# A change to a kernel

A Trainium2 kernel in raw Bass. Each change is traced through the code before it is run; then its result is given, and at the end why.

## The inputs

From the reference program:

~~~python
D_MODEL = 1024
BATCH = 1
SEQ = 256
DEPTH = 1
HEAD_DIM = 64
MOBA_HEADS = 8
MOBA_WIDTH = MOBA_HEADS * HEAD_DIM
MOBA_BLOCK = 256
MOBA_TOPK = 3
MOBA_Q_CHUNK = 16
DIFF_HEADS = 4
DIFF_QK_DIM = HEAD_DIM
DIFF_V_DIM = 2 * HEAD_DIM
DIFF_WIDTH = DIFF_HEADS * DIFF_V_DIM
MIX_WIDTH = MOBA_WIDTH + DIFF_WIDTH
IN_SPLITS = (MOBA_WIDTH, MOBA_WIDTH, MOBA_WIDTH,
             DIFF_HEADS * 2 * DIFF_QK_DIM, DIFF_HEADS * 2 * DIFF_QK_DIM, DIFF_WIDTH)
IN_COLS = sum(IN_SPLITS)
ATTN_Q_BLOCK = 128
ROPE_THETA = 10000.0
EPS = 1e-6
NEG_INF = -1e30
PEER_HEADS = 8
PEER_NKEYS = 128
PEER_EXPERTS = PEER_NKEYS * PEER_NKEYS
PEER_DK = 256
PEER_HALF = PEER_DK // 2
PEER_TOPK = 16
PEER_TOK_CHUNK = 128
MEM_LEN = 256
N_BRANCH = 3
MIX_W = D_MODEL // 2
CONV_K = 3
SB_HEADS = 8
SB_HEAD_DIM = MIX_W // SB_HEADS
SB_BLOCK = 128
RET_HEADS = 4
RET_HEAD_DIM = MIX_W // RET_HEADS
RET_CHUNK = 128
XA_HEADS = 4
XA_HEAD_DIM = D_MODEL // XA_HEADS
D_FF = 4 * D_MODEL
ROPE_BASE = 10000.0
def setup_inputs(seed=0):
    out = dict(first_inputs(seed))
    for name, value in second_inputs(seed + 1).items():
        if name != "x":
            out[name + "_2"] = value
    return out
def setup_inputs(seed=0):
    import zlib
    import numpy as np
    out = dict(_drawn_inputs(seed))
    spreads = {}
    factors = {'attn_norm': 3.49,
     'q_norm_moba': 6.968,
     'k_norm_moba': 8.0,
     'q_norm_diff': 8.0,
     'k_norm_diff': 8.0,
     'lambda_k1': 183.936,
     'lambda_q2': 7.039,
     'lambda_k2': 8.0,
     'moba_out_gain': 7.491,
     'diff_out_gain': 8.0,
     'ffn_norm': 8.0,
     'norm_mix_g_2': 3.257,
     'b_gate_2': 8.0,
     'conv_b_2': 7.764,
     'ret_norm_g_2': 8.0,
     'norm_xa_g_2': 8.0,
     'norm_mem_g_2': 8.0,
     'norm_mlp_g_2': 16.607,
     'final_g_2': 21.632,
     'lambda_q1': 64.0}
    for name, (base, spread) in spreads.items():
        noise = np.random.default_rng([zlib.crc32(name.encode()), seed]).standard_normal(out[name].shape)
        drawn = base * np.exp(spread * noise) if base else spread * noise
        out[name] = __import__('jax').numpy.asarray(drawn.astype(out[name].dtype))
    for name, factor in factors.items():
        out[name] = (out[name] * factor).astype(out[name].dtype)
    return out
~~~

## The kernel

This version passes the check below. Parts that the changes do not touch are left out, as marked.

~~~python
from contextlib import ExitStack
import numpy as np
import concourse.bass as bass
from concourse import mybir
F32 = mybir.dt.float32
F32R = mybir.dt.float32r
U32 = mybir.dt.uint32
ALU = mybir.AluOpType
ACT = mybir.ActivationFunctionType
AX = mybir.AxisListType.X
P = 128
D = 1024
KT = D // P
T = 256
TT = T // P
EPS = 1e-6
NEG = -1e30
LAMBDA_INIT = 0.2
RING = 4
# ... lines 20 to 29 stand in the diff
N_CHUNKS = 0
for _name, _n in STREAM:
    FIRST[_name] = N_CHUNKS
# ... lines 33 to 49 left out
for _name, _n in [("cos", 256), ("sin", 256), ("decay", 4 * SC), ("mask", SC), ("tri", 128), ("ones", 128)]:
    C3[_name] = (_c, _n)
# ... lines 52 to 64 stand in the diff
        for g in range(4):
            add((name, "hT", g))
# ... lines 67 to 71 left out
    def transposed(name, n, first):
        for c in range(n):
            add((name, c), first + 2 * c + 1)
# ... lines 75 to 78 left out
        for half in range(2):
            add(("qkT", g, half))
    for step in range(12 + 4):
# ... lines 82 to 91 left out
    for keys, _, _ in memory_work(16):
        for key, chunk in keys:
            add(key, chunk)
    for g in range(4):
# ... lines 96 to 111 stand in the diff
    for w in range(2):
# ... lines 113 to 148 left out
    norm("mlp")
    transposed("mlp_up", 16, FIRST["mlp_up"])
# ... lines 151 to 157 stand in the diff
DVE_CHUNKS = [FIRST["w_in"] + 4 * g + 7 for g in range(4)]
# ... lines 159 to 170 left out
def split_order():
    keys = []
    for name in ("attn", "mem", "mixT", "ffn", "mix", "reT", "sbT", "xa", "xo_h", "mlp"):
        if name in NORMS:
            keys += [(name, "hT", g) for g in range(4)]
# ... lines 176 to 182 stand in the diff
        def S(name):
            if name not in sems:
                sems[name] = ctx.enter_context(nc.semaphore(name))
            return sems[name]
        start = -(-nc.sbuf_base // 32) * 32
        place = [0]
        def tensor_at(name, shape, dtype, off):
            return nc.alloc_sbuf_tensor_at(name, [P] + shape, dtype, offset=start + 4 * off)
        def tensor(name, shape, dtype=F32):
            off = place[0]
            place[0] += -(-int(np.prod(shape)) // 8) * 8
            assert start + 4 * place[0] <= nc.sbuf_usable_end
            return tensor_at(name, shape, dtype, off)
        ring = tensor("ring", [RING, CHUNK])
        w_hi = tensor("w_hi", [RING, CHUNK], F32R)
        w_lo = tensor("w_lo", [RING, CHUNK], F32R)
        hT_at = place[0]
        hT_hi = tensor("hT_hi", [KT, T], F32R)
        hT_lo = tensor("hT_lo", [KT, T], F32R)
# ... lines 202 to 211 stand in the diff
        hid_hl = tensor_at("hidden_hl", [2, 32, T], F32R, arena_at + 16384)
# ... lines 213 to 225 stand in the diff
        used = [0]
        def stats(n):
            used[0] += n
            assert used[0] <= 512
            return stat[:, used[0] - n:used[0]]
        def tiles(ap, t=TT):
            return ap.rearrange("p (t n) -> p t n", t=t)
        ident = con("ident")
# ... lines 234 to 237 left out
        hT = [(hT_hi[:, k, :], hT_lo[:, k, :]) for k in range(KT)]
        xn = tiles(A(0, 2048))
# ... lines 240 to 253 left out
        hd_rs = [stats(16) for _ in range(4)]
        nmax, psums, prec = stats(32), stats(32), stats(32)
# ... lines 256 to 282 stand in the diff
        nat2 = [rq, rk, sv, rv, rg]
# ... lines 284 to 307 left out
        def open_bank(pe, key):
            n = at[key][0]
            if n >= 8:
                pe.wait_ge(bank_evacuated[n % 8], n // 8)
            return banks[n % 8]
        def take(eng, key):
            n, chunk, results, _ = at[key]
            if chunk is None:
                eng.wait_ge(result_done, results)
            else:
                eng.wait_ge(chunk_done, chunk + 1)
            return banks[n % 8]
        def evac_sem(key):
            return bank_evacuated[at[key][0] % 8]
# ... lines 322 to 327 stand in the diff
            def mark(self, ins):
                ins.then_inc(self.sem, 1)
                self.n += 1
            def sync(self):
                if self.n:
                    self.eng.wait_ge(self.sem, self.n)
            def link(self, ins):
                self.mark(ins)
                self.sync()
        split_at = split_order()
        def nat_keys(name):
            if name == "y":
                return [(("y", t, half), t, slice(512 * half, 512 * half + 512))
                        for t in range(TT) for half in range(2)]
            return [((name, n, t), t, slice(512 * n, 512 * n + 512)) for n in range(2) for t in range(TT)]
# ... lines 343 to 363 left out
        def _(pe):
            def weight(c, cols):
                return w_hi[:, c % RING, cols], w_lo[:, c % RING, cols]
            def wait_weight(c):
                pe.wait_ge(S("lo_made"), c + 1)
            def product(out_, stationary, moving, start, stop):
                pe.matmul(out_, stationary[0], moving[0], start=start, stop=False)
                pe.matmul(out_, stationary[0], moving[1], start=False, stop=False)
                return pe.matmul(out_, stationary[1], moving[0], start=False, stop=stop)
# ... lines 373 to 396 left out
            def transposed_into(out_, c, ready=None):
                for k in range(KT):
                    if ready and k % 2 == 0:
                        ready(k // 2)
                    mm = product(out_, weight(c, slice(k * P, (k + 1) * P)), h_(k), k == 0, k == KT - 1)
                mm.then_inc(chunk_done, 1)
            def transposed(name, pair, ready=None):
                bank = open_bank(pe, (name, pair))
                for j in range(2):
                    c = FIRST[name] + 2 * pair + j
                    wait_weight(c)
                    transposed_into(bank[:, j * T:(j + 1) * T], c, ready if j == 0 else None)
            def turn(key, parts):
                bank = open_bank(pe, key)
                for i, part in enumerate(parts):
                    mm = pe.transpose(bank[:, i * P:(i + 1) * P], part, ident)
                mm.then_inc(result_done, 1)
# ... lines 414 to 424 left out
            def normed(name):
                return lambda g: wait_evacuated(pe, (name, "hT", g))
# ... lines 427 to 486 left out
            for g in range(4):
                turn(("mixT", g), [att[:, t, k * P:(k + 1) * P] for k in (2 * g, 2 * g + 1) for t in range(TT)])
            for n in range(2):
# ... lines 490 to 566 stand in the diff
            for c in range(4):
                transposed("in_sqk", c)
            for w in range(2):
                pe.wait_ge(S("ret_roped"), w + 1)
                src = tiles((rqr, rkr)[w])
# ... lines 572 to 576 left out
            def score_T(key, kT_, qT_):
                bank = open_bank(pe, key)
                pe.matmul(bank[:, 0:T], kT_[:, 0:P], qT_, start=True, stop=True)
                pe.matmul(bank[:, T:SC], kT_[:, P:T], qT_[:, P:T], start=True, stop=True)\
                  .then_inc(result_done, 1)
# ... lines 582 to 682 left out
        def _(act):
            own = Own(act, "act_own")
            made = [0]
            def hi_parts(last):
                while made[0] <= min(last, N_CHUNKS - 1):
                    c = made[0]
                    act.wait_ge(slot_loaded[c % RING], 16 * (c // RING + 1))
                    if c >= RING:
                        act.wait_ge(chunk_done, c - RING + 1)
                    nc.scalar.activation(w_hi[:, c % RING, :], ring[:, c % RING, :], ACT.Copy)\
                      .then_inc(S("hi_made"), 1)
                    made[0] += 1
            def hi_before(key):
                last = at[key][3]
                hi_parts(last + RING - 1 if last >= 0 else 1)
            def copy_out(key, dst, scale=1.0, n=512, last=True, src=None):
                hi_before(key)
                bank = take(act, key)
                ins = nc.scalar.activation(dst, bank[:, 0:n] if src is None else src(bank), ACT.Copy, scale=scale)
                if last:
                    ins.then_inc(evac_sem(key), 1)
            def split_hi(key, dsts, gains=None):
                hi_before(key)
                bank = take(act, key)
                for i, dst in enumerate(dsts):
# ... lines 708 to 714 stand in the diff
                            act.wait_ge(S(f"x_loaded{t}"), 16)
                        nc.scalar.activation(junk[:, t, :], src[:, t, :], ACT.Square,
                                             accum_out=ss[name][:, 0, t:t + 1]).then_inc(S("sumsq"), 1)
                    return
# ... lines 719 to 724 stand in the diff
                            wait_evacuated(act, key)
                    cols = slice(512 * n, 512 * n + 512)
                    nc.scalar.activation(junk[:, t, cols], src[:, t, cols], ACT.Square,
                                         accum_out=ss[name][:, n, t:t + 1]).then_inc(S("sumsq"), 1)
# ... lines 729 to 732 left out
            act.dma_start(c1[:, :], c1_in).then_inc(S("c1_loaded"), 16)
# ... lines 734 to 737 left out
            nc.scalar.activation(lam[:, 2:4], lam[:, 0:2], ACT.Exp).then_inc(S("lam_exp"), 1)
            for n in range(6):
                for t in range(TT):
                    hi_before(("w_in", n, t))
                    bank = take(act, ("w_in", n, t))
                    if n < 4:
                        nc.scalar.activation(sq1[n][:, t * 512:(t + 1) * 512], bank[:, :], ACT.Square)\
                          .then_inc(S("squares"), 1)
# ... lines 746 to 779 left out
            nc.scalar.activation(xn, att, ACT.Square).then_inc(S("att_squares"), 1)
            memory_out(16)
            act.wait_ge(S("head_gain"), 1)
            for g in range(4):
                ks = (2 * g, 2 * g + 1)
                split_hi(("mixT", g), [hT[k] for k in ks], [ghead[:, k:k + 1] for k in ks])
            sumsq("ffn", xs, xn)
# ... lines 787 to 846 stand in the diff
# ... lines 847 to 854 left out
            for q in range(2):
# ... lines 856 to 859 left out
                nc.scalar.activation(e, e, ACT.Ln, bias=1.0).then_inc(S("log_ready"), 1)
# ... lines 861 to 905 left out
                ins.then_inc(evac_sem(("xs", h)), 1)
# ... lines 907 to 925 left out
        def _(pool):
# ... lines 927 to 948 left out
            def lo_part(slot, c):
                pool.wait_ge(S("hi_made"), c + 1)
                nc.gpsimd.tensor_tensor(w_lo[:, slot, :], ring[:, slot, :], w_hi[:, slot, :].bitcast(F32),
                                        ALU.subtract).then_inc(S("lo_made"), 1)
            def lo_parts(last):
                last = min(last, N_CHUNKS - 1)
                while made[0] <= last:
# ... lines 956 to 961 left out
                    elif made[0] in DVE_CHUNKS:
                        pool.wait_ge(S("lo_by_dve"), DVE_CHUNKS.index(made[0]) + 1)
                        nc.gpsimd.memset(lo_mark, 0.0).then_inc(S("lo_made"), 1)
                        made[0] += 1
                    else:
# ... lines 967 to 973 stand in the diff
# ... lines 974 to 978 left out
# ... lines 979 to 1007 stand in the diff
            for name in ("xa", "mlp", "final"):
                norm(name)
        @block.vector
        def _(dve):
            own = Own(dve, "dve_own")
            v = nc.vector
            def split_lo(key, dsts, gains=None):
                bank = take(dve, key)
                dve.wait_ge(S("split_hi"), split_at[key])
                for i, dst in enumerate(dsts):
                    b = bank[:, i * T:(i + 1) * T]
                    if gains is None:
                        ins = v.tensor_tensor(dst[1], b, dst[0].bitcast(F32), ALU.subtract)
                    else:
                        ins = v.scalar_tensor_tensor(dst[1], b, gains[i], dst[0].bitcast(F32), ALU.mult, ALU.subtract)
                ins.then_inc(evac_sem(key), 1)
            def scaled(name, t, src, dst):
                dve.wait_ge(S("rstd"), 2 * seq[name] + t + 1)
                v.tensor_scalar(dst[:, t, :], src[:, t, :], rstd[name][:, t:t + 1], None, ALU.mult)\
                 .then_inc(S("xn_ready"), 1)
# ... lines 1028 to 1031 left out
            def norm(name, src, dst, gcol):
                for t in range(TT):
                    scaled(name, t, src, dst)
                norm_low(name, gcol)
            def add(key, t, cols):
                v.tensor_tensor(xs[:, t, cols], xs[:, t, cols], take(dve, key)[:, :], ALU.add)\
                 .then_inc(evac_sem(key), 1)
# ... lines 1039 to 1107 left out
            for step in range(12 + 2):
# ... lines 1109 to 1135 left out
                if step >= 2:
# ... lines 1137 to 1145 left out
                    ins.then_inc(evac_sem(("pv", u)), 1)
# ... lines 1147 to 1161 left out
            for g in range(4):
                ks = (2 * g, 2 * g + 1)
# ... lines 1164 to 1169 stand in the diff
                own.sync()
# ... lines 1171 to 1262 stand in the diff
            sin = o_c3["sin"].rearrange("p (t n) -> p t n", t=TT)
# ... lines 1264 to 1394 left out
                v.scalar_tensor_tensor(y_out[:, t, :], xs[:, t, :], rstd["final"][:, t:t + 1], fgain,
                                       ALU.mult, ALU.mult).then_inc(S("y_ready"), 1)
# ... lines 1397 to 1403 left out
    cols = CHUNK * P // k
    w = w.reshape(k // P, P, n // cols, cols)
    return w.transpose(2, 1, 0, 3).reshape(-1, P, CHUNK)
def rows(vec):
    return np.broadcast_to(np.asarray(vec).reshape(1, -1), (P, np.asarray(vec).size))
# ... lines 1409 to 1420 left out
    diag = np.where(i[None, :] <= i[:, None], f(0), f(NEG))
# ... lines 1422 to 1433 left out
def kernel(**inputs):
# ... lines 1435 to 1438 left out
    w_in, w_in_2 = a["w_in"][0], a["w_in_2"][0]
    h = 512
# ... lines 1441 to 1454 stand in the diff
        "in_gate": transposed_chunks(w_in_2[:, 10 * h:]),
# ... lines 1456 to 1468 left out
        np.eye(P, dtype=f), rows(np.arange(P, dtype=f)), columns(a["attn_norm"]), columns(a["ffn_norm"]),
# ... lines 1470 to 1478 left out
    arrays = {
# ... lines 1480 to 1485 stand in the diff
    nc = bacc.Bacc("TRN2", target_bir_lowering=False, num_devices=1)
# ... lines 1487 to 1492 left out
~~~

## The check

Each version is built for the chip and then run in the instruction-level simulator with its race detector on. The run must end, and the outputs must be finite and agree with the reference within bounds. A version can fail by a data race, a semaphore race, a deadlock, NaN or inf, wrong values, a read of memory that it has not written, or a refusal by the build. The simulator fills memory that was never written with NaN and refuses most reads of bytes that still belong to an earlier tile.

## Change 1, to the kernel above

~~~diff
--- before.py
+++ after.py
@@ -20,10 +20,15 @@
 CHUNK = 1024
 SC = 384
 PEER_H, PEER_K, NKEY = 8, 16, 128
-EXPERT_CHUNKS = NKEY
-EXPS_AT = 80
-EARLY_CHUNKS = 96
-STREAM = [("w_in", 24), ("xk", 8), ("xv", 8), ("w_out", 8), ("query", 16), ("down", EXPERT_CHUNKS), ("up", EXPERT_CHUNKS),
+EXPERTS = NKEY * NKEY
+UNITS = TT * PEER_H
+SLOTS = UNITS * PEER_K
+BATCH = 4
+GATHERS = 13
+DIAGS = 8
+FIRST_LO = 10
+FIRST_GATHERS = 8
+STREAM = [("w_in", 24), ("xk", 8), ("xv", 8), ("w_out", 8), ("query", 16),
           ("in_nat", 20), ("in_sqk", 8), ("in_conv", 12), ("in_gate", 24), ("branch", 12), ("w_o", 8),
           ("xq", 8), ("xo", 8), ("mlp_up", 32), ("mlp_down", 32)]
 FIRST = {}
@@ -52,13 +57,13 @@
     _c += _n
 N_C3 = _c
 LAST = {_name: FIRST[_name] + _n - 1 for _name, _n in STREAM}
-BEFORE = {"ffn": "w_out", "mix": "up", "xa": "w_o", "mlp": "xo", "final": "mlp_down"}
+BEFORE = {"ffn": "w_out", "mix": "query", "xa": "w_o", "mlp": "xo", "final": "mlp_down"}
 HALVES = {"mix": [(0, 0), (1, 0), (0, 1), (1, 1)]}
 for _name in ("ffn", "xa", "mlp", "final"):
     HALVES[_name] = [(0, 0), (0, 1), (1, 0), (1, 1)]
 NORMS = ["attn", "mem", "ffn", "mix", "xa", "mlp", "final"]
 def plan():
-    order, passed = [], {}
+    order = []
     def add(key, chunk=None):
         order.append((key, chunk))
     def norm(name):
@@ -96,16 +101,14 @@
         add(("mixT", g))
     natural("w_out", 2, 4, FIRST["w_out"])
     norm("ffn")
-    transposed("query", 8, FIRST["query"])
-    for t in range(TT):
-        for q in range(4):
-            add(("sub", t, q))
-    passed[len(order)] = FIRST["down"] + EARLY_CHUNKS - 1
-    for g in range(2):
-        add(("slotT", g))
+    for h in range(PEER_H + 1):
+        if h < PEER_H:
+            add(("query", h), FIRST["query"] + 2 * h + 1)
+        if h > 0:
+            add(("sub", h - 1))
     for t in range(TT):
         for half in range(2):
-            add(("y", t, half), LAST["up"] if t else None)
+            add(("y", t, half))
     norm("mix")
     natural("in_nat", 5, 4, FIRST["in_nat"])
     transposed("in_sqk", 4, FIRST["in_sqk"])
@@ -151,7 +154,7 @@
     natural("mlp_down", 2, 16, FIRST["mlp_down"])
     table, results, last = {}, 0, -1
     for n, (key, chunk) in enumerate(order):
-        last = chunk if chunk is not None else passed.get(n, last)
+        last = chunk if chunk is not None else last
         results += chunk is None
         table[key] = (n, chunk, results, last)
     return table
@@ -176,7 +179,7 @@
         else:
             keys += [(name, g) for g in range(2 if name in ("reT", "sbT") else 4)]
     return {key: i + 1 for i, key in enumerate(keys)}
-def build(nc, x_in, mem_in, stream, sub_keys, c1_in, c2_in, c3_in, fg_in, out):
+def build(nc, x_in, mem_in, stream, sub_keys, experts, ffn_rows, c1_in, c2_in, c3_in, fg_in, out):
     at = plan()
     with ExitStack() as ctx:
         sems = {}
@@ -202,10 +205,10 @@
         xs = tensor("x_res", [TT, D])
         c1 = tensor("c1", [N_C1])
         stat = tensor("stat", [512])
-        slotT_mem = tensor("slotT", [4 * (T + 8)])
+        diag_mem = tensor("diag", [DIAGS * P])
         arena_at = place[0]
         arena = tensor("arena", [32768])
-        onehots_mem = tensor_at("onehot_rows", [2 * KT * T], F32, hT_at)
+        late_rows = tensor_at("late_rows", [2 * KT * T], F32, hT_at)
         conv_hl = tensor_at("conv_hl", [2, 4, T], F32R, arena_at + 23424)
         sb_hl = tensor_at("stick_hl", [2, 4, T], F32R, arena_at + 21376)
         re_hl = tensor_at("ret_hl", [2, 4, T], F32R, arena_at + 14848)
@@ -213,13 +216,9 @@
         banks = [ctx.enter_context(nc.psum_tensor(f"bank{b}", [P, 512], F32)) for b in range(8)]
         slot_loaded = [S(f"slot_loaded{s}") for s in range(RING)]
         bank_evacuated = [S(f"bank_evacuated{b}") for b in range(8)]
-        tile_banks = banks[RING:2 * RING]
-        assert all(at[("slotT", g)][0] % 8 < RING for g in range(2))
         chunk_done, result_done = S("chunk_done"), S("result_done")
         def A(off, n):
             return arena[:, off:off + n]
-        def Wk(off, n):
-            return A(EARLY_CHUNKS * T + off, n)
         def con(name):
             o, n = C1[name]
             return c1[:, o:o + n]
@@ -256,27 +255,31 @@
         lam = stats(8)
         o_ss, o_rs = stats(24), stats(24)
         ghead = stats(8)
-        scores = Wk(0, 4096).rearrange("p (t j n) -> p t j n", t=TT, j=16)
-        top_s = Wk(4096, 512).rearrange("p (t j n) -> p t j n", t=TT, j=16)
-        top_u = Wk(4608, 512).bitcast(U32).rearrange("p (t j n) -> p t j n", t=TT, j=16)
-        top_f = Wk(5120, 512).rearrange("p (t j n) -> p t j n", t=TT, j=16)
-        slotT = slotT_mem[:, :].rearrange("p (w t) -> p w t", w=4)
-        cand = Wk(0, 2048).rearrange("p (h n) -> p h n", h=8)
-        best_s = Wk(2048, 256).rearrange("p (t h n) -> p t h n", t=TT, h=8)
-        pos_u = Wk(2304, 256).bitcast(U32).rearrange("p (t n) -> p t n", t=TT)
-        half_u = Wk(2560, 512).bitcast(U32).rearrange("p (w t n) -> p w t n", w=2, t=TT)
-        half_f = Wk(3072, 512).rearrange("p (w t n) -> p w t n", w=2, t=TT)
-        slots = Wk(3584, 512)
-        slot_i = slots.rearrange("p (w t n) -> p w t n", w=2, t=TT)
-        gates = Wk(2304, 256).rearrange("p (t n) -> p t n", t=TT)
-        gsum = stats(32)
-        tok_slots = stats(4).rearrange("p (b w) -> p b w", b=2)
-        onehotA = onehots_mem[:, 0:1024].rearrange("p (b t n) -> p b t n", b=2, t=4)
-        onehotB = onehots_mem[:, 1024:2048].rearrange("p (b t n) -> p b t n", b=2, t=4)
-        sq_rows = onehots_mem[:, 2048:3072].rearrange("p (b n) -> p b n", b=4)
-        queryT = A(4096, 4096).rearrange("p (j t) -> p j t", j=16)
+        gain_rows = A(2048, 1024)
+        dot_junk = [A(2048, 1024), A(3072, 1024)]
+        queryT = A(4096, 4096).rearrange("p (h w t) -> p h w t", h=8, w=2)
         subk = A(8192, 2048).rearrange("p (j n) -> p j n", j=16)
-        S_by_tok = arena[:, :].rearrange("p (j t) -> p j t", t=T)
+        scores = A(10240, 4096).rearrange("p (h t w n) -> p h t w n", h=8, t=TT, w=2)
+        top_s = A(14336, 32).rearrange("p (w n) -> p w n", w=2)
+        top_u = A(14368, 32).bitcast(U32).rearrange("p (w n) -> p w n", w=2)
+        top_f = A(14400, 32).rearrange("p (w n) -> p w n", w=2)
+        pos_u = A(14432, 16).bitcast(U32)
+        half_u = A(14464, 32).bitcast(U32).rearrange("p (w n) -> p w n", w=2)
+        half_f = A(14496, 32).rearrange("p (w n) -> p w n", w=2)
+        slot_i = A(14528, 32).rearrange("p (w n) -> p w n", w=2)
+        w_slot = A(14560, 16)
+        gelus = A(14576, 16)
+        cand = A(14592, 256)
+        same = A(14848, 512)
+        best_s = A(15360, 256).rearrange("p (u n) -> p u n", u=UNITS)
+        expert_u = A(15616, 256).bitcast(U32)
+        gates = A(15872, 256)
+        dots = A(16128, 256)
+        neg_best, gsum, grec = stats(UNITS), stats(UNITS), stats(UNITS)
+        diag = diag_mem[:, :].rearrange("p (b n) -> p b n", b=DIAGS)
+        rows_buf = [A(16384 + 2048 * i, 2048) for i in range(8)] + [A(4096 + 2048 * i, 2048) for i in range(3)] \
+            + [late_rows[:, 2048 * i:2048 * i + 2048] for i in range(2)]
+        assert len(rows_buf) == GATHERS
         z2 = A(0, 8 * SC).rearrange("p (h n) -> p h n", h=8)
         ebuf = A(3072, 8 * SC).rearrange("p (h n) -> p h n", h=8)
         sv, rq, rk, rv, rg = (tiles(A(6144 + 1024 * i, 1024)) for i in (2, 0, 1, 3, 4))
@@ -322,6 +325,12 @@
         def wait_evacuated(eng, key):
             n = at[key][0]
             eng.wait_ge(bank_evacuated[n % 8], n // 8 + 1)
+        def used_by(eng, slot):
+            n_tile = PEER_H * PEER_K
+            if slot % n_tile == n_tile - 1:
+                eng.wait_ge(result_done, at[("y", slot // n_tile, 1)][2])
+            else:
+                eng.wait_ge(S("slot_used"), slot - slot // n_tile + 1)
         class Own:
             def __init__(self, eng, name):
                 self.eng, self.sem, self.n = eng, S(name), 0
@@ -490,77 +499,35 @@
                 natural("w_out", 4, n, h_, FIRST["w_out"],
                         (lambda g: wait_evacuated(pe, ("mixT", g))) if n == 0 else None)
             norm("ffn", xn)
-            for c in range(8):
-                transposed("query", c, normed("ffn") if c == 0 else None)
             pe.wait_ge(S("subk_loaded"), 16)
-            for c in range(8):
-                wait_evacuated(pe, ("query", c))
+            def sub_scores(h):
+                wait_evacuated(pe, ("query", h))
+                bank = open_bank(pe, ("sub", h))
+                for t in range(TT):
+                    for w in range(2):
+                        i = 2 * t + w
+                        mm = pe.matmul(bank[:, i * P:(i + 1) * P], queryT[:, h, w, t * P:(t + 1) * P],
+                                       subk[:, 2 * h + w, :], start=True, stop=True)
+                mm.then_inc(result_done, 1)
+            for h in range(PEER_H + 1):
+                if h < PEER_H:
+                    transposed("query", h, normed("ffn") if h == 0 else None)
+                if h > 0:
+                    sub_scores(h - 1)
             for t in range(TT):
-                for q in range(4):
-                    bank = open_bank(pe, ("sub", t, q))
-                    for i in range(4):
-                        mm = pe.matmul(bank[:, i * P:(i + 1) * P], queryT[:, 4 * q + i, t * P:(t + 1) * P],
-                                       subk[:, 4 * q + i, :], start=True, stop=True)
-                    mm.then_inc(result_done, 1)
-            for t in range(TT):
-                for q in range(4):
-                    wait_evacuated(pe, ("sub", t, q))
-            def down_four(it):
-                for s in range(RING):
-                    pe.wait_ge(S("lo_made"), it * RING + (FIRST["down"] + s + 1))
-                    if not (isinstance(it, int) and it == 0):
-                        pe.wait_ge(S("gelu_done"), it * RING + (s - RING + 1))
-                    transposed_into(tile_banks[s][:, 0:T], s)
-            down_four(0)
-            with pe.Fori(1, EARLY_CHUNKS // RING) as it:
-                down_four(it)
-            pe.wait_ge(S("slots_ready"), 1)
-            turn(("slotT", 0), [slot_i[:, w, t, :] for w in range(2) for t in range(TT)])
-            turn(("slotT", 1), [gates[:, t, :] for t in range(TT)])
-            with pe.Fori(EARLY_CHUNKS // RING, EXPERT_CHUNKS // RING) as it:
-                down_four(it)
-            pe.wait_ge(S("gelu_done"), EXPERT_CHUNKS)
-            def gate_pair(it):
-                for b in range(2):
-                    later = not (isinstance(it, int) and it == 0)
-                    for who in ("dve_rows", "act_rows", "pool_rows"):
-                        pe.wait_ge(S(who), it * 2 + (b + 1))
-                    if later:
-                        pe.wait_ge(S("gated"), it * 2 + (b - 1))
-                    for i in range(4):
-                        mm = pe.matmul(banks[b][:, i * P:(i + 1) * P], onehotA[:, b, i, :], onehotB[:, b, i, :],
-                                       start=True, stop=True)
-                    mm.then_inc(S("gate_mats"), 1)
-            gate_pair(0)
-            with pe.Fori(1, T // 8) as it:
-                gate_pair(it)
-            y_banks = [[open_bank(pe, ("y", t, half)) for half in range(2)] for t in range(TT)]
-            pe.wait_ge(S("gated"), T // 4)
-            def up_tile(s, t, first, last):
-                for half in range(2):
-                    mm = product(y_banks[t][half][:, :], [part[:, t * P:(t + 1) * P] for part in hT[s]],
-                                 weight(s, slice(half * 512, (half + 1) * 512)), first, last)
-                    if last and t == 0:
-                        mm.then_inc(result_done, 1)
-                return mm
-            def up_ready(it, s):
-                pe.wait_ge(S("lo_made"), it * RING + (FIRST["up"] + s + 1))
-                pe.wait_ge(S("S_split"), it * RING + (s + 1))
-            def up_four(it):
-                for s in range(RING):
-                    up_ready(it, s)
-                    for t in range(TT):
-                        mm = up_tile(s, t, isinstance(it, int) and s == 0, False)
-                    mm.then_inc(chunk_done, 1)
-            n_up = EXPERT_CHUNKS // RING
-            up_four(0)
-            with pe.Fori(1, n_up - 1) as it:
-                up_four(it)
-            for s in range(RING):
-                up_ready(n_up - 1, s)
-                up_tile(s, 0, False, s == RING - 1)
-            for s in range(RING):
-                up_tile(s, 1, False, s == RING - 1).then_inc(chunk_done, 1)
+                y_banks = [open_bank(pe, ("y", t, half)) for half in range(2)]
+                n_tile = PEER_H * PEER_K
+                for i in range(n_tile):
+                    slot = t * n_tile + i
+                    pe.wait_ge(S("diag_made"), slot + 1)
+                    for half in range(2):
+                        mm = pe.matmul(y_banks[half][:, :], diag[:, slot % DIAGS, :],
+                                       rows_buf[slot % GATHERS][:, D + 512 * half:D + 512 * half + 512],
+                                       start=(i == 0), stop=(i == n_tile - 1))
+                        if i == n_tile - 1:
+                            mm.then_inc(result_done, 1)
+                    if i < n_tile - 1:
+                        mm.then_inc(S("slot_used"), 1)
             norm("mix", xn)
             for n in range(5):
                 natural("in_nat", 4, n, h_, FIRST["in_nat"], normed("mix") if n == 0 else None)
@@ -708,7 +675,7 @@
                     ins = nc.scalar.activation(dst[0], bank[:, i * T:(i + 1) * T], ACT.Copy,
                                                scale=1.0 if gains is None else gains[i])
                 ins.then_inc(S("split_hi"), 1)
-            def sumsq(name, src, junk):
+            def sumsq(name, src, junk, of=range(TT)):
                 if name not in HALVES:
                     for t in range(TT):
                         if name == "attn":
@@ -719,6 +686,8 @@
                 last = LAST[BEFORE[name]]
                 hi_parts(last - 1)
                 for i, (n, t) in enumerate(HALVES[name]):
+                    if t not in of:
+                        continue
                     hi_parts(last - 1 if i < 2 and name != "mix" else last if t == 0 else last + RING - 1)
                     for key, tile, cols in nat_keys(ADDED[name]):
                         if tile == t and cols.start == 512 * n:
@@ -787,60 +756,43 @@
             norm_out("ffn", con("g_ffn"))
             act.wait_ge(S("kv_parked"), 16 * 8)
             act.dma_start(subk, sub_keys).then_inc(S("subk_loaded"), 16)
-            for c in range(8):
-                copy_out(("query", c), queryT[:, 2 * c:2 * c + 2, :])
-            for t in range(TT):
-                for q in range(4):
-                    copy_out(("sub", t, q), scores[:, t, 4 * q:4 * q + 4, :])
-            hi_parts(FIRST["down"] + RING - 1)
-            def high_four(it, first, gelu):
-                for s in range(RING):
-                    act.wait_ge(slot_loaded[s], it * 16 + 16 * (first // RING + 2))
-                    act.wait_ge(chunk_done, it * RING + (first + s + 1))
-                    nc.scalar.activation(w_hi[:, s, :], ring[:, s, :], ACT.Copy).then_inc(S("hi_made"), 1)
-                    if gelu:
-                        nc.scalar.activation(arena[:, bass.ds(it * (RING * T) + s * T, T)], tile_banks[s][:, 0:T],
-                                             ACT.Gelu).then_inc(S("gelu_done"), 1)
-            with act.Fori(0, EXPS_AT // RING) as it:
-                high_four(it, FIRST["down"], True)
-            act.wait_ge(S("gate_args"), 1)
-            nc.scalar.activation(gates, best_s.rearrange("p t h n -> p t (h n)"), ACT.Exp).then_inc(S("gate_exps"), 1)
-            with act.Fori(EXPS_AT // RING, EARLY_CHUNKS // RING) as it:
-                high_four(it, FIRST["down"], True)
-            made[0] = FIRST["down"] + EARLY_CHUNKS + RING
-            copy_out(("slotT", 0), slotT[:, 0:2, 0:T], src=lambda bank: tiles(bank[:, :]))
-            copy_out(("slotT", 1), slotT[:, 2, 0:T], n=T, last=False)
-            copy_out(("slotT", 1), slotT[:, 3, 0:T], n=T, scale=-1.0)
-            with act.Fori(EARLY_CHUNKS // RING, EXPERT_CHUNKS // RING) as it:
-                high_four(it, FIRST["down"], True)
-            def squares(it, step):
-                for i in range(2):
-                    ins = nc.scalar.activation(sq_rows[:, step % 4, i * P:(i + 1) * P], con("iota"), ACT.Square,
-                                               scale=-1.0, bias=slotT[:, 1, bass.ds(it * 16 + (4 * step + i), 1)])
-                ins.then_inc(S("act_squares"), 1)
-            def rows_i2(it):
-                first = isinstance(it, int) and it == 0
-                for step in range(4):
-                    if not first or step >= 3:
-                        act.wait_ge(S("act_rows"), it * 4 + (step - 2))
-                    squares(it, step + 1)
-                    if not first or step >= 2:
-                        act.wait_ge(S("gate_mats"), it * 4 + (step - 1))
-                    act.wait_ge(S("act_squares"), it * 4 + (step + 1))
-                    for i in range(2):
-                        tok = bass.ds(it * 16 + (4 * step + i), 1)
-                        ins = nc.scalar.activation(onehotB[:, step % 2, i, :], sq_rows[:, step, i * P:(i + 1) * P],
-                                                   ACT.Relu, scale=slotT[:, 3, tok], bias=slotT[:, 2, tok])
-                    ins.then_inc(S("act_rows"), 1)
-            act.wait_ge(chunk_done, LAST["down"] + 1)
-            squares(0, 0)
-            rows_i2(0)
-            with act.Fori(1, T // 16) as it:
-                rows_i2(it)
-            with act.Fori(0, EXPERT_CHUNKS // RING - 1) as it:
-                high_four(it, FIRST["up"], False)
-            made[0] = FIRST["up"] + EXPERT_CHUNKS
-            sumsq("mix", xs, xn)
+            act.dma_start(gain_rows, ffn_rows).then_inc(S("gain_loaded"), 16)
+            for h in range(PEER_H + 1):
+                if h < PEER_H:
+                    copy_out(("query", h), queryT[:, h, :, :])
+                if h > 0:
+                    copy_out(("sub", h - 1), scores[:, h - 1, :, :, :])
+            hi_parts(LAST["query"] + RING)
+            def gate_exps(u):
+                act.wait_ge(S("gate_args"), u + 1)
+                nc.scalar.activation(gates[:, 16 * u:16 * u + 16], best_s[:, u, :], ACT.Exp,
+                                     bias=neg_best[:, u:u + 1], accum_out=gsum[:, u:u + 1])\
+                  .then_inc(S("gate_exps"), 1)
+            def weigh(slot):
+                act.wait_ge(S("dots"), slot + BATCH)
+                g = gelus[:, slot % 16:slot % 16 + BATCH]
+                own.link(nc.scalar.activation(g, dots[:, slot:slot + BATCH], ACT.Gelu))
+                act.wait_ge(S("gates_ready"), slot // PEER_K + 1)
+                for i in range(slot, slot + BATCH):
+                    own.mark(nc.scalar.activation(w_slot[:, i % 16:i % 16 + 1], gelus[:, i % 16:i % 16 + 1],
+                                                  ACT.Copy, scale=gates[:, i:i + 1]))
+                own.sync()
+                for i in range(slot, slot + BATCH):
+                    if i >= DIAGS:
+                        used_by(act, i - DIAGS)
+                    nc.scalar.activation(diag[:, i % DIAGS, :], ident, ACT.Copy,
+                                         scale=w_slot[:, i % 16:i % 16 + 1]).then_inc(S("diag_made"), 1)
+            for u in range(UNITS):
+                if u == 0:
+                    for first in range(2):
+                        gate_exps(first)
+                for b in range(PEER_K // BATCH):
+                    weigh(u * PEER_K + b * BATCH)
+                    if b == 2 and u + 2 < UNITS:
+                        gate_exps(u + 2)
+                    if u == PEER_H and b == 2:
+                        sumsq("mix", xs, xn, (0,))
+            sumsq("mix", xs, xn, (1,))
             for a, first, w in c3_parts:
                 act.dma_start(A(a, w), c3_in[:, first:first + w]).then_inc(S("c3_loaded"), 16)
             norm_out("mix", con("g_mix"))
@@ -967,7 +919,6 @@
                         lo_part(made[0] % RING, made[0])
                         made[0] += 1
             own.link(nc.gpsimd.memset(minus_half, -0.5))
-            nc.gpsimd.memset(slotT[:, :, T:T + 8], 0.0)
             norm("attn")
             for g in range(4):
                 lo_parts(FIRST["w_in"] + 4 * (g + 1) - 1 + RING + 1)
@@ -979,29 +930,25 @@
             rsqrt(o_rs[:, 0:16], o_ss[:, 0:16], 1.0 / 64, S("att_rstd"))
             rsqrt(o_rs[:, 16:24], o_ss[:, 16:24], 1.0 / 128, S("att_rstd"))
             norm("ffn")
-            lo_parts(LAST["down"] + 2)
-            def copy_token(it, step):
-                nc.gpsimd.tensor_copy(tok_slots[:, step % 2, :], slotT[:, 1:3, bass.ds(it * 8 + (4 * step + 3), 1)]
-                                      .rearrange("p w o -> p (w o)")).then_inc(S("token_copied"), 1)
-            def token_rows(it):
-                for b in range(2):
-                    if not (isinstance(it, int) and it == 0):
-                        pool.wait_ge(S("gate_mats"), it * 2 + (b - 1))
-                    pool.wait_ge(S("token_copied"), it * 2 + (b + 1))
-                    if not (isinstance(it, int) and it == 0 and b == 0):
-                        pool.wait_ge(S("pool_rows"), it * 2 + b)
-                    copy_token(it, b + 1)
-                    tok = tok_slots[:, b, :]
-                    nc.gpsimd.tensor_scalar(onehotB[:, b, 3, :], con("iota"), tok[:, 0:1], tok[:, 1:2],
-                                            ALU.is_equal, ALU.mult).then_inc(S("pool_rows"), 1)
-            for g in range(2):
-                wait_evacuated(pool, ("slotT", g))
-            copy_token(0, 0)
-            pool.wait_ge(chunk_done, LAST["down"] + 1)
-            token_rows(0)
-            with pool.Fori(1, T // 8) as it:
-                token_rows(it)
-            norm("mix")
+            lo_parts(FIRST["query"] + FIRST_LO - 1)
+            def gather(slot):
+                u, b = slot // PEER_K, slot % GATHERS
+                pool.wait_ge(S("experts_ready"), u + 1)
+                if slot >= GATHERS:
+                    used_by(pool, slot - GATHERS)
+                elif slot >= 8:
+                    wait_evacuated(pool, ("sub", PEER_H - 1))
+                nc.gpsimd.indirect_dma_start(
+                    out=rows_buf[b], out_offset=None, in_=experts,
+                    in_offset=bass.IndirectOffsetOnAxis(ap=expert_u[:, slot:slot + 1], axis=0))\
+                  .then_inc(S(f"rows_landed{b}"), 16)
+            for slot in range(SLOTS):
+                if slot == FIRST_GATHERS:
+                    lo_parts(LAST["query"] + RING)
+                if slot == (PEER_H + 2) * PEER_K:
+                    norm_tile("mix", 0)
+                gather(slot)
+            norm_tile("mix", 1)
             lo_parts(FIRST["in_gate"] + 11 + RING + 4)
             pool.wait_ge(S("ret_sums"), 1)
             rsqrt(r_rs, r_ss, 1.0 / 128, S("ret_rstd"))
@@ -1164,6 +1111,9 @@
                 split_lo(("mixT", g), [hT[k] for k in ks], [ghead[:, k:k + 1] for k in ks])
             add_and_scale("ffn", lambda t: scaled("ffn", t, xs, xn))
             norm_low("ffn", con("g_ffn"))
+            dve.wait_ge(S("gain_loaded"), 16)
+            for t in range(TT):
+                own.mark(v.tensor_tensor(xn[:, t, :], xn[:, t, :], gain_rows, ALU.mult))
             def top16(vals, best, idx):
                 own.link(v.max(best[:, 0:8], vals))
                 own.mark(v.max_index(idx[:, 0:8], best[:, 0:8], vals))
@@ -1171,92 +1121,73 @@
                 own.link(v.match_replace(vals, best[:, 0:8], vals, -3.0e38))
                 own.link(v.max(best[:, 8:16], vals))
                 own.mark(v.max_index(idx[:, 8:16], best[:, 8:16], vals))
-            for t in range(TT):
-                for j in range(16):
-                    wait_evacuated(dve, ("sub", t, j // 4))
-                    top16(scores[:, t, j, :], top_s[:, t, j, :], top_u[:, t, j, :])
-            own.sync()
-            own.link(v.tensor_copy(top_f, top_u))
-            for t in range(TT):
-                ts = top_s[:, t].rearrange("p (h w) n -> p h w n", w=2)
-                for h in range(8):
-                    own.mark(v.tensor_tensor(cand[:, h, :].rearrange("p (a b) -> p a b", a=16),
-                                             ts[:, h, 0, :].unsqueeze(2).to_broadcast([P, 16, 16]),
-                                             ts[:, h, 1, :].unsqueeze(1).to_broadcast([P, 16, 16]), ALU.add))
+            def select(u):
+                t, h = u // PEER_H, u % PEER_H
+                wait_evacuated(dve, ("sub", h))
                 own.sync()
-                for h in range(8):
-                    top16(cand[:, h, :], best_s[:, t, h, :], pos_u[:, t, h * 16:(h + 1) * 16])
+                for w in range(2):
+                    top16(scores[:, h, t, w, :], top_s[:, w, :], top_u[:, w, :])
                 own.sync()
-                own.mark(v.tensor_scalar(half_u[:, 0, t, :], pos_u[:, t, :], 4, None, ALU.logical_shift_right))
-                own.mark(v.tensor_scalar(half_u[:, 1, t, :], pos_u[:, t, :], 15, None, ALU.bitwise_and))
+                own.mark(v.tensor_copy(top_f, top_u))
+                own.link(v.tensor_tensor(cand.rearrange("p (a b) -> p a b", a=16),
+                                         top_s[:, 0, :].unsqueeze(2).to_broadcast([P, 16, 16]),
+                                         top_s[:, 1, :].unsqueeze(1).to_broadcast([P, 16, 16]), ALU.add))
+                top16(cand, best_s[:, u, :], pos_u)
                 own.sync()
-                own.link(v.tensor_copy(half_f[:, :, t, :], half_u[:, :, t, :]))
-                tf = top_f[:, t].rearrange("p (h w) n -> p h w n", w=2)
+                own.mark(v.tensor_scalar(half_u[:, 0, :], pos_u, 4, None, ALU.logical_shift_right))
+                own.mark(v.tensor_scalar(half_u[:, 1, :], pos_u, 15, None, ALU.bitwise_and))
+                v.tensor_scalar(neg_best[:, u:u + 1], best_s[:, u, 0:1], -1.0, None, ALU.mult)\
+                 .then_inc(S("gate_args"), 1)
+                own.sync()
+                own.link(v.tensor_copy(half_f, half_u))
                 for w in range(2):
-                    for h in range(8):
-                        eq = cand[:, h, :].rearrange("p (k a) -> p k a", k=16)
-                        own.mark(v.tensor_tensor(eq, half_f[:, w, t, h * 16:(h + 1) * 16].unsqueeze(2)
-                                                 .to_broadcast([P, 16, 16]),
-                                                 con("iota")[:, 0:16].unsqueeze(1).to_broadcast([P, 16, 16]),
-                                                 ALU.is_equal))
-                    own.sync()
-                    for h in range(8):
-                        eq = cand[:, h, :].rearrange("p (k a) -> p k a", k=16)
-                        own.mark(v.tensor_tensor(eq, eq, tf[:, h, w, :].unsqueeze(1).to_broadcast([P, 16, 16]),
-                                                 ALU.mult))
-                    own.sync()
-                    own.link(v.tensor_reduce(slot_i[:, w, t, :], cand.rearrange("p h (k a) -> p (h k) a", a=16),
-                                             AX, ALU.add))
-            bs = best_s.rearrange("p t h n -> p (t h) n")
-            own.link(v.tensor_copy(gsum[:, 0:16].unsqueeze(2), bs[:, :, 0:1]))
-            v.tensor_tensor(bs, bs, gsum[:, 0:16].unsqueeze(2).to_broadcast([P, 16, 16]), ALU.subtract)\
-             .then_inc(S("gate_args"), 1)
-            dve.wait_ge(S("gate_exps"), 1)
-            gt = gates.rearrange("p t (h n) -> p (t h) n", n=16)
-            own.link(v.tensor_reduce(gsum[:, 0:16], gt, AX, ALU.add))
-            own.link(v.reciprocal(gsum[:, 16:32], gsum[:, 0:16]))
-            v.tensor_tensor(gt, gt, gsum[:, 16:32].unsqueeze(2).to_broadcast([P, 16, 16]), ALU.mult)\
-             .then_inc(S("slots_ready"), 1)
-            for g in range(2):
-                wait_evacuated(dve, ("slotT", g))
-            def onehot_rows(it, b):
-                if not (isinstance(it, int) and it == 0):
-                    dve.wait_ge(S("gate_mats"), it * 2 + (b - 1))
-                v.tensor_tensor(onehotA[:, b], con("iota").unsqueeze(1).to_broadcast([P, 4, P]),
-                                slotT[:, 0, bass.ds(it * 8 + 4 * b, 4)].unsqueeze(2).to_broadcast([P, 4, P]),
-                                ALU.is_equal)
-                tok = bass.ds(it * 8 + (4 * b + 2), 1)
-                ins = v.tensor_scalar(onehotB[:, b, 2, :], con("iota"), slotT[:, 1, tok], slotT[:, 2, tok],
-                                      ALU.is_equal, ALU.mult)
-                ins.then_inc(S("dve_rows"), 1)
-            def apply_gates(it, step, b):
-                dve.wait_ge(S("gate_mats"), it * 2 + (step + 1))
-                s4 = S_by_tok[:, :, bass.ds(it * 8 + 4 * step, 4)]
-                v.tensor_tensor(s4, s4, banks[b][:, :].rearrange("p (t j) -> p j t", t=4), ALU.mult)\
-                 .then_inc(S("gated"), 1)
-            dve.wait_ge(chunk_done, LAST["down"] + 1)
-            onehot_rows(0, 0)
-            onehot_rows(0, 1)
-            apply_gates(0, 0, 0)
-            with dve.Fori(1, T // 8) as it:
-                onehot_rows(it, 0)
-                apply_gates(it, -1, 1)
-                onehot_rows(it, 1)
-                apply_gates(it, 0, 0)
-            apply_gates(T // 8 - 1, 1, 1)
-            dve.wait_ge(S("gated"), T // 4)
-            def split_four(it):
-                for s in range(RING):
-                    if not (isinstance(it, int) and it == 0):
-                        dve.wait_ge(chunk_done, it * RING + (FIRST["up"] + s - RING + 1))
-                    tile = arena[:, bass.ds(it * (RING * T) + s * T, T)]
-                    v.tensor_scalar(hT[s][0], tile, 1.0, None, ALU.mult).then_inc(S("S_hi"), 1)
-                    dve.wait_ge(S("S_hi"), it * RING + (s + 1))
-                    v.tensor_tensor(hT[s][1], tile, hT[s][0].bitcast(F32), ALU.subtract).then_inc(S("S_split"), 1)
-            split_four(0)
-            with dve.Fori(1, EXPERT_CHUNKS // RING) as it:
-                split_four(it)
-            add_and_scale("mix", lambda t: scaled("mix", t, xs, xn))
+                    own.mark(v.tensor_tensor(same[:, 256 * w:256 * w + 256].rearrange("p (k a) -> p k a", k=16),
+                                             half_f[:, w, :].unsqueeze(2).to_broadcast([P, 16, 16]),
+                                             con("iota")[:, 0:16].unsqueeze(1).to_broadcast([P, 16, 16]),
+                                             ALU.is_equal))
+                own.sync()
+                for w in range(2):
+                    eq = same[:, 256 * w:256 * w + 256].rearrange("p (k a) -> p k a", k=16)
+                    own.mark(v.tensor_tensor(eq, eq, top_f[:, w, :].unsqueeze(1).to_broadcast([P, 16, 16]), ALU.mult))
+                own.sync()
+                own.link(v.tensor_reduce(slot_i.rearrange("p w n -> p (w n)"),
+                                         same.rearrange("p (k a) -> p k a", a=16), AX, ALU.add))
+                v.scalar_tensor_tensor(expert_u[:, 16 * u:16 * u + 16], slot_i[:, 0, :], float(NKEY), slot_i[:, 1, :],
+                                       ALU.mult, ALU.add).then_inc(S("experts_ready"), 1)
+            def finish_gates(u):
+                dve.wait_ge(S("gate_exps"), u + 1)
+                own.link(v.reciprocal(grec[:, u:u + 1], gsum[:, u:u + 1]))
+                g = gates[:, 16 * u:16 * u + 16]
+                v.tensor_scalar(g, g, grec[:, u:u + 1], None, ALU.mult).then_inc(S("gates_ready"), 1)
+            def dot(slot):
+                b = slot % GATHERS
+                dve.wait_ge(S(f"rows_landed{b}"), 16 * (slot // GATHERS + 1))
+                if slot >= 2:
+                    dve.wait_ge(S("dots"), slot - 1)
+                v.tensor_tensor_reduce(out=dot_junk[slot % 2], in0=xn[:, slot // (PEER_H * PEER_K), :], in1=rows_buf[b][:, 0:D],
+                                       scale=1.0, scalar=0.0, op0=ALU.mult, op1=ALU.add,
+                                       accum_out=dots[:, slot:slot + 1]).then_inc(S("dots"), 1)
+            mix = {(cols.start // 512, t): (key, t, cols) for key, t, cols in nat_keys("y")}
+            def mix_tile(t):
+                for n in range(2):
+                    add(*mix[n, t])
+                for n in range(2):
+                    wait_evacuated(dve, mix[n, t][0])
+                scaled("mix", t, xs, xn)
+            for u in range(2):
+                select(u)
+            for u in range(2):
+                finish_gates(u)
+            for u in range(UNITS):
+                for k in range(PEER_K):
+                    if k == PEER_K // 2 and u + 2 < UNITS:
+                        select(u + 2)
+                    dot(u * PEER_K + k)
+                if u + 2 < UNITS:
+                    finish_gates(u + 2)
+                if u == PEER_H:
+                    mix_tile(0)
+            mix_tile(1)
             norm_low("mix", con("g_mix"))
             dve.wait_ge(S("c3_loaded"), 16 * len(c3_parts))
             cos = o_c3["cos"].rearrange("p (t n) -> p t n", t=TT)
@@ -1441,14 +1372,10 @@
     cut = [w_in[:, h * i:h * i + h] for i in (0, 1, 3, 4, 2, 5)]
     seg = [w_in_2[:, h * i:h * i + h] for i in range(10)]
     cb, cc, ch, sq, sk, sv, rq, rk, rv, rg = seg
-    down = a["peer_down"][0].reshape(NKEY, EXPERT_CHUNKS, KT, P)
-    up = a["peer_up"][0].reshape(NKEY, EXPERT_CHUNKS, CHUNK)
     parts = {
         "w_in": natural_chunks(np.concatenate(cut, 1)),
         "w_out": natural_chunks(a["w_out"][0]),
         "query": transposed_chunks(a["peer_query"][0]),
-        "down": down.transpose(1, 3, 2, 0).reshape(-1, P, CHUNK),
-        "up": up.transpose(1, 0, 2),
         "in_nat": natural_chunks(np.concatenate([rq, rk, sv, rv, rg], 1)),
         "in_sqk": transposed_chunks(np.concatenate([sq, sk], 1)),
         "in_conv": transposed_chunks(np.concatenate([cb, cc, ch], 1)),
@@ -1480,6 +1407,7 @@
         "x": tokens(a["x"][0]).reshape(P, TT, D), "mem": tokens(a["mem_2"][0]).reshape(P, TT, D),
         "stream": np.concatenate([parts[name] for name, _ in STREAM]),
         "sub_keys": a["peer_sub_keys"][0].reshape(16, NKEY, P).transpose(2, 0, 1),
+        "experts": np.concatenate([a["peer_down"][0], a["peer_up"][0]], 1), "ffn_rows": rows(a["ffn_norm"]),
         "c1": c1, "c2": c2, "c3": c3, "fgain": rows(a["final_g_2"]),
     }
     arrays = {k: np.ascontiguousarray(v) for k, v in arrays.items()}
~~~

### Trace

1. Hunks in order.
   - Constants: the expert streams go; `UNITS` = 16, `SLOTS` = 256, `BATCH` = 4, `GATHERS` = 13, `DIAGS` = 8, `FIRST_LO` = 10, `FIRST_GATHERS` = 8.
   - `BEFORE["mix"]` becomes "query"; `plan` interleaves ("query", h) with ("sub", h-1), then four y banks as results.
   - `build` takes `experts` and `ffn_rows`; `slotT` becomes `diag` (1024 floats), and `late_rows` aliases hT.
   - Arena views are new: `gain_rows`, `dot_junk`, `scores`, small scratch, 11 of the 13 `rows_buf`.
   - `used_by` waits on `slot_used` or `result_done`.
   - PE: sub scores per head, then one diagonal matmul pair per slot.
   - ACT: `sumsq` gains `of`; `gate_exps`, `weigh`, and a split mix sumsq are new.
   - Pool: `gather` over 256 slots on `rows_landed{b}`, with `norm_tile("mix", 0)` at one slot.
   - DVE: xn times gain, `select`, `finish_gates`, `dot`, `mix_tile`.
   - Host: table [16384, 2048] and gain rows.

2. Do the views overlap? `rows_buf` 0..7 cover 16384..32767 and 8..10 cover 4096..10239, over `queryT` and `subk`; 11 and 12 cover the 4096 floats of hT. Scores fill 10240..14335 and scratch runs from 14336 to 16383 (dots end at 16384). Buffers 8..12 are first filled under `wait_evacuated(pool, ("sub", PEER_H - 1))`. That copy follows PE's last sub matmul, and PE's matmuls complete in order, so the query and hT reads are over. Buffers 0..7 wait for `experts_ready`, which follows DVE's wait for sub 0, which follows ACT's `kv_parked` wait. No overlap is live.

3. Is `xn` changed under PE's transposes? `norm_low("ffn")` lies in omitted lines; `split_lo` takes each bank with a `result_done` wait, and it reads every hT bank if it keeps the usual form. The gain multiply follows. `gain_rows` is also `dot_junk[0]`; the multiplies are marked and `select(0)` calls `own.sync()` before any dot. Closed by that call.

4. Could the interleaved query phase stall? Pool makes lo parts for query chunks 0..9 and then needs `experts_ready` 1 for gathers 0..7. PE can run queries 0..4 and subs 0..3. ACT's `hi_before(("query", 4))` goes to local chunk 12, which needs chunk 8 done; it is. Sub 0 is evacuated, `select(0)` finishes, gathers 0..7 issue, then `lo_parts(LAST["query"] + RING)` runs. Gather 8 waits for sub 7, for which all weights can now come. This part moves.

5. Dots and junk. `dot(slot)` waits `rows_landed{b}` for 16*(slot//13+1); each buffer has its own semaphore and its next gather waits for use, so no two in-flight DMAs share a count. The Trainium skill's DMA page warns of exactly that sharing; here it does not occur. Junk buffers alternate and `dots >= slot - 1` orders the write two back.

6. Diagonals. `weigh(0)` waits dots >= 4, forms Gelu, links, scales, syncs, then writes diag 0..3. From i = 8, `used_by(act, i - 8)` guards reuse. Count of `slot_used`: slots 0..126 give 1..127, slot 127 gives none, slot 128 gives 128, slot s in tile 1 gives s. `used_by` for s in tile 1 waits s - 1 + 1 = s. They agree; slot 127 uses the result of ("y", 0, 1). At u = 0 ACT has exps 0 and 1, and `gates_ready` 1 comes from `finish_gates(0)` before the dots. First trip moves.

7. Middle trip, u = 3: DVE selects 5 after eight dots, finishes dots to 63, then `finish_gates(5)` waits gate_exps 6. ACT issues `gate_exps(5)` after `weigh(56)`, which needs dots 60 only. Pool reaches gather 63 after slot 50 is used. Diag 50 belongs to `weigh(48)`, needing dots 52, ahead of which DVE is not held. It moves.

8. The tile boundary, u = 8, deserves the same count. DVE does dots 128..143, `finish_gates(10)`, then `mix_tile(0)`. ACT at b == 2 has done `weigh(136)`, `gate_exps(10)`, then `sumsq("mix", xs, xn, (0,))`, which waits for DVE's y adds. Those adds precede `scaled`, and tile 0's results came from slot 127, so ACT gets past and runs `weigh(140)` with dots = 144. Diags reach 143.

9. Now `mix_tile(0)` ends in `scaled("mix", 0, ...)`, whose line is `dve.wait_ge(S("rstd"), 2 * seq[name] + t + 1)`. Who supplies that count? The pool loop runs `norm_tile("mix", 0)` only `if slot == (PEER_H + 2) * PEER_K`, that is slot 160, before gather 160 and after gathers 0..159. The body of `norm_tile` is in omitted lines; no printed earlier call produces mix's tile 0.

10. Can Pool reach slot 160 while DVE stands there? Gather s waits `used_by(pool, s - 13)`. Gather 156 waits for slot 143, which is used. Gather 157 waits for slot 144: `slot_used` >= 144. Only 143 is reached until PE multiplies slot 144, which needs `diag_made` 145. ACT's `weigh(144)` waits `dots` >= 148. Dots 144..147 belong to u = 9 on DVE, after `mix_tile(0)`. DVE waits for rstd from Pool, Pool for PE, PE for ACT, ACT for DVE: a closed ring.

11. Does anything release it? `experts_ready` 10 is already given by `select(9)` in u = 7, so it is not the holder. The gather window is the holder: 144 finished dots plus 13 buffers stop Pool after gather 156, three short of gather 159. No timing changes these counts.

12. Remaining places, briefly. At the end, `mix_tile(1)` needs `norm_tile("mix", 1)` after the last gather, and all 256 dots precede it; that order is sound. Y banks of tile 1 differ from those DVE adds from in tile 0, so no collision. Matmul output is 512 fp32, one bank. `expert_u` receives integers at most 16383, exact in fp32. The stat columns rise by 12 net; the total lies in omitted lines. `diag` is 32 floats smaller than `slotT`. Operands of the indirect DMA come from the Pool queue, the engine the skill gives for indirect DMA.

13. Weighing: memory reuse, semaphore counts and the early phases close on their waits. The ring at gather 157 is met on every schedule, with a small doubt for the omitted `norm_tile` and `seq`. The forecast is a hang: DVE in `scaled` for mix tile 0, Pool before gather 157.

Verdict before the run: it deadlocks (chance of passing: 4 in 100).

### Result

The version deadlocked.

~~~text
DeadlockException: Deadlock detected!
simulate(): machine quiescent with 42 timeline(s) still parked — deadlock:
  core 0 I-11633: parked on SemWait { wait: SyncWait { sync_type: semaphore, id: 163, ant_name: Some("rstd"), wait_mode: sem_ge_imm, wait_value: Some(7), wait_reg: None }, receive_overhead_ns: 7 }
  core 0 I-12701: parked on SemWait { wait: SyncWait { sync_type: semaphore, id: 118, ant_name: Some("lo_made"), wait_mode: sem_ge_reg, wait_value: None, wait_reg: Some("SP_tmp_82") }, receive_overhead_ns: 0 }
  core 0 I-2109: parked on SemWait { wait: SyncWait { sync_type: semaphore, id: 128, ant_name: Some("diag_made"), wait_mode: sem_ge_imm, wait_value: Some(145), wait_reg: None }, receive_overhead_ns: 29 }
[cut]
~~~

## Trying a fix

Steps 9 to 11 found it: `rstd` 7 is DVE's wait in `scaled` for mix tile 0, `diag_made` 145 PE's for slot 144. The message is cut before Pool. The repair must place `norm_tile("mix", 0)` between gathers 143 and 157; 144 does not depend on `GATHERS`.

~~~diff
--- before.py
+++ after.py
@@ -946,5 +946,5 @@
                 if slot == FIRST_GATHERS:
                     lo_parts(LAST["query"] + RING)
-                if slot == (PEER_H + 2) * PEER_K:
+                if slot == (PEER_H + 1) * PEER_K:
                     norm_tile("mix", 0)
                 gather(slot)
~~~

Before gather 144 Pool has issued every row that dots up to 143 need; gather 143 asks only for slot 130. ACT's sums for tile 0 follow DVE's adds, which need no later gather, so `rstd` can reach 7 and gathers resume. Semaphore totals and memory stay the same. The remaining risks are the omitted `norm_tile` body and the end of tile 1, which the hang kept from running; both look sound. Chance of passing: 85 in 100.

The patched version passed the check.

The run confirms that the ring is gone and that tile 1 finishes; it was not run on a chip. The patch cures the fault. It gives up only the lead of gathers 144 to 156 over `norm_tile("mix", 0)`, since Pool now stands there until ACT has summed tile 0, if the left-out body of `norm_tile` waits for those sums. No run tried another place between 144 and 157. The "must" before the run holds only while the DVE's and ACT's order and `GATHERS` stay as they are: by the same counts, moving only `scaled` for tile 0 behind the dots of unit 9 would also let Pool reach slot 160 (not run). `norm_tile("mix", 1)` follows every gather and needs no mending.

## Why change 1 failed

The rule comes from the code: each engine meets the waits of its own stream in order, so work that another engine awaits may not stand behind work that the other engine's wait holds back. Before the change, the DVE's `add_and_scale("mix", ...)` came after its whole expert phase and Pool's `norm("mix")` after its token rows, and Pool had no gathers to interleave. A chip would hang too (not run).

The trace in hindsight. The forecast was right. Steps 9 and 10 decided it, and both hold. Steps 3, 9 and 12 rested partly on omitted lines: the body of `norm_low`, the body of `norm_tile` and `seq`, and the total of stat columns. The printed 7 settles `seq["mix"]` = 3, and the parked rstd wait confirms that no earlier call supplied the count. The early query phase in step 4 is settled, since PE reached slot 144. The build settles the stat total, and the patched version's pass bears out step 3's order and the end of tile 1 in step 12.

To carry over. When a pipeline with a fixed number of buffers gets a side task placed at an iteration index on several engines, compute how far the producer can run past the consumer's blocking wait, here 13 gathers past 144 dots, and compare that with the index at which the producer does the awaited work. That index must also lie behind everything the consumer needs to get as far as its wait, here gather 143.
